# A change to a kernel

A Trainium2 kernel in Tile. Each change is traced through the code before it is run; then its result is given, and at the end why.

## The inputs

From the reference program:

~~~python
D_MODEL = 1024
BATCH = 1
SEQ = 1024
DEPTH = 2
N_META = 16
N_A_LAYERS = DEPTH // 2
N_B_LAYERS = DEPTH - N_A_LAYERS
POOL_WINDOWS = (2, 4, 8, 16)
N_POOL_GROUPS = len(POOL_WINDOWS)
POOL_GROUP_DIM = D_MODEL // N_POOL_GROUPS
HEAD_DIM = 64
N_Q_HEADS = D_MODEL // HEAD_DIM
N_KV_HEADS = max(1, N_Q_HEADS // 8)
GROUP = N_Q_HEADS // N_KV_HEADS
ATTN_DIM = N_Q_HEADS * HEAD_DIM
KV_DIM = N_KV_HEADS * HEAD_DIM
WINDOW = 128
BLOCK = 128
N_BUCKETS = 32
MAX_DISTANCE = 128
D_FF = (((8 * D_MODEL + 2) // 3 + 255) // 256) * 256
EPS = 1e-6
PAD_FRONT = (-N_META) % BLOCK
DEPTH_2 = 1
D_MIX = D_MODEL
D_A = D_MIX // 2
D_B = D_MIX - D_A
HEAD_A = 64
G_A = D_A // HEAD_A
HEAD_B = 64
H_B = D_B // HEAD_B
CHUNK = 128
DECAY_RANK = 64
ICLR_RANK = 64
LN_EPS = 1e-5
GN_EPS = 64e-5
ALPHA = (2 * DEPTH_2) ** 0.25
BETA = (8 * DEPTH_2) ** -0.25
N_COLS_A = 3 * D_A
N_COLS_B = 4 * D_B + DECAY_RANK + ICLR_RANK
N_COLS = N_COLS_A + N_COLS_B
_drawn_inputs = setup_inputs
def setup_inputs(seed=0):
    out = dict(first_inputs(seed))
    for name, value in second_inputs(seed + 1).items():
        if name != "x":
            out[name + "_2"] = value
    return out
def setup_inputs(seed=0):
    import zlib
    import numpy as np
    out = dict(_drawn_inputs(seed))
    spreads = {}
    factors = {'b_k': 24.984,
     'b_q': 3.522,
     'sinks': 8.0,
     'ln_v_g_2': 6.254,
     'ln_v_b_2': 28.554,
     'w_up_2': 4.854,
     'k_k_2': 25.876,
     'gn_g_2': 8.0,
     'gn_b_2': 42.921,
     'ln_b_2': 2.858,
     'b_spatial_2': 3.606}
    for name, (base, spread) in spreads.items():
        noise = np.random.default_rng([zlib.crc32(name.encode()), seed]).standard_normal(out[name].shape)
        drawn = base * np.exp(spread * noise) if base else spread * noise
        out[name] = __import__('jax').numpy.asarray(drawn.astype(out[name].dtype))
    for name, factor in factors.items():
        out[name] = (out[name] * factor).astype(out[name].dtype)
    return out
~~~

## The kernel

This version passes the check below. Parts that the changes do not touch are left out, as marked.

~~~python
import math
from contextlib import ExitStack
import numpy as np
import concourse.bass as bass
import concourse.tile as tile
from concourse import mybir
F32 = mybir.dt.float32
F32R = mybir.dt.float32r
AF = mybir.ActivationFunctionType
ALU = mybir.AluOpType
AX = mybir.AxisListType
PSUM = bass.MemoryType.PSUM
DRAM = bass.MemoryType.DRAM
D = 1024
KT = 8
T = 1024
NM = 16
TM = T + NM
DFF = 2816
NF = DFF // 128
EPS = 1e-6
NEG = -1e30
WINDOWS = (2, 4, 8, 16)
H0 = (((0, 264, 88), (264, 264, 88)), ((528, 512, 128),))
H1 = (((16, 512, 128),), ((528, 512, 128),))
HT = 528
NT = 67
WSETS = 4
ALPHA = 2.0 ** 0.25
LN_EPS = 1e-5
GN_EPS = 64e-5
CDEC = -0.5 * math.exp(-0.5)
# ... lines 33 to 45 left out
VEC, NVEC = _vec_layout()
def _col(v):
    return np.ascontiguousarray(v.reshape(-1, 128).T)
def host_arrays(x, meta_tokens, norm_mix_pre, norm_mix_post, norm_ffn_pre, norm_ffn_post, pool_w,
# ... lines 50 to 57 left out
    a["hs_tok"] = np.concatenate([np.zeros((16, D), np.float32), hs], axis=0)
    wgu = f(w_gate_up).reshape(2, KT, 128, 2, NF, 128)
    a["wgu"] = np.ascontiguousarray(wgu.transpose(0, 4, 3, 2, 1, 5)).reshape(2, 2 * NF, 128, 1024)
    a["wdn"] = np.ascontiguousarray(f(w_down).reshape(2, NF, 128, 1024))
    pw = f(pool_w)[0].reshape(4, 2, 128, 256)
    a["pw"] = np.ascontiguousarray(pw.transpose(2, 0, 1, 3)).reshape(128, 2048)
    cols = {}
    for nm, arr in (("mpre", norm_mix_pre), ("mpost", norm_mix_post), ("fpre", norm_ffn_pre), ("fpost", norm_ffn_post)):
# ... lines 66 to 78 left out
    for nm, arr in (("mu", mu_b_2), ("b_ada", b_ada_2), ("c", c_2), ("w0", w0_2), ("a0", a0_2), ("k_k", k_k_2),
                    ("k_a", k_a_2), ("r_k", r_k_2), ("gn_g", gn_g_2), ("gn_b", gn_b_2), ("lnv_g", ln_v_g_2),
                    ("lnv_b", ln_v_b_2), ("ln_g", ln_g_2), ("ln_b", ln_b_2)):
# ... lines 82 to 93 left out
    for nm, (o, w) in VEC.items():
# ... lines 95 to 97 left out
def const_arrays():
    c = {}
    band = np.zeros((2, 128, 4, 112), np.float32)
    for z in range(2):
        for i, w in enumerate(WINDOWS):
            for t in range(112):
                n = min(t + 1, w) if z == 0 else w
# ... lines 105 to 129 left out
WAIT = {
# ... lines 131 to 135 left out
VECTOR = {
# ... lines 137 to 142 left out
PRIO = 50
PRIO2 = 50
PRIO3 = 60
class Weights:
    def __init__(self, h, l):
        self.h, self.l = h, l
    def at(self, col):
        n = 1024 // len(self.h)
        i, c = col // n, col % n
        return self.h[i][:, c:c + 128], self.l[i][:, c:c + 128]
class K:
    def __init__(self, tc, A, out):
        self.tc, self.nc, self.A, self.out = tc, tc.nc, A, out
        self.t = 0.0
        self.events = set()
        self.res = dict(ring=1)
        self.threads = []
        self.nw = 0
        self.freed = []
        self.last = None
    def spawn(self, gen, prio=1):
        self.threads.append([gen, 0.0 + self.t, prio, None])
    def ready(self, th):
        w = th[3]
# ... lines 167 to 199 left out
    def can(self, th):
        w = th[3]
        return w[1] in self.events if w[0] == "ev" else self.res[w[1]] >= w[2]
    def eng(self, name, i, k):
        return self.nc.vector if VECTOR[name[:2]][i] >> k & 1 else self.nc.gpsimd
    def soon(self, n):
        return self.tc.high_priority(offset=n)
    def mm(self, out, lhsT, rhs, start=True, stop=True):
        n = 1
        for d in out.shape[1:]:
            n *= d
        m = out.shape[0]
        if lhsT.dtype == F32R:
            self.t += max(n / 2.25, 104.0 if m > 64 else 64.0) + 4
        elif m > 64:
            self.t += max(n / 0.6, 213.0)
        else:
            self.t += max(n / 0.87, 93.0 if m > 32 else 50.0)
        self.last = self.nc.tensor.matmul(out, lhsT, rhs, start=start, stop=stop).ins
    def tp(self, out, src, n=128):
        self.t += 107.0
        self.last = self.nc.tensor.transpose(out, src, self.eye[:n, :n]).ins
    def after(self, ins, what=None):
        self.tc.add_manual_dep(ins.ins, (what or self.last).name, mybir.DependencyInfo(mybir.DependencyClass.NoSync, mybir.DependencyReason.SCHED_ONLY), reason="after")
    def load(self, out, src):
        self.after(self.nc.sync.dma_start(out=out, in_=src))
    def mm3(self, ps, units, w, first=True, last=True):
        n = len(units)
        for i, (wt, col, u, v) in enumerate(units):
            a, b = wt.at(col)
            self.mm(ps[:, :w], a, u, first and i == 0, False)
            self.mm(ps[:, :w], a, v, False, False)
            self.mm(ps[:, :w], b, u, False, last and i == n - 1)
        yield 0
    def ht(self, name, dt=F32, shape=(HT,)):
        return self.ap.tile([128, *shape], dt, tag="t", name=name, bufs=NT)
    def tt(self, name, dt=F32):
        return self.ht(name, dt)[:, :512]
    def tiny(self, tag, name, w=8):
        return self.cp.tile([128, w], F32, tag=tag, name=name, bufs=3)
    def pg(self, name):
        return self.ps.tile([128, 512], F32, tag="g", name=name)
    def pss(self, name):
        return self.p2.tile([128, 512], F32, tag="s", name=name)
    def v(self, name, k):
        o, _ = VEC[name]
        return self.vecs[:, o + k:o + k + 1]
    def split_weight(self, src, name, gain=None, halves=False):
        nc = self.nc
        raw = self.wp.tile([128, 1024], F32, tag="wr", name=f"wr_{name}", bufs=2)
        if halves:
            h = [self.ht(f"wh{i}_{name}", F32R, (512,)) for i in range(2)]
            l = [self.ht(f"wl{i}_{name}", F32R, (512,)) for i in range(2)]
            dep = self.last
        else:
            h = [self.wp.tile([128, 1024], F32R, tag="wh", name=f"wh_{name}", bufs=WSETS)]
            l = [self.wp.tile([128, 1024], F32R, tag="wl", name=f"wl_{name}", bufs=WSETS)]
            self.nw += 1
            dep = self.freed[self.nw - WSETS - 1] if self.nw > WSETS else None
        ld = nc.sync.dma_start(out=raw if len(src.shape) == 2 else raw.rearrange("p (f c) -> p f c", f=src.shape[1]), in_=src)
        if dep is not None:
            self.after(ld, dep)
        n = 1024 // len(h)
        for i in range(len(h)):
            r = raw[:, n * i:n * i + n]
            if gain is None:
                nc.scalar.activation(out=h[i], in_=r, func=AF.Copy)
                nc.vector.tensor_tensor(out=l[i], in0=r, in1=h[i].bitcast(F32), op=ALU.subtract)
                continue
            for k in range(KT):
                c, g = slice(128 * k, 128 * k + 128), self.v(gain, k)
                nc.scalar.activation(out=h[i][:, c], in_=r[:, c], func=AF.Copy, scale=g)
                nc.vector.scalar_tensor_tensor(out=l[i][:, c], in0=r[:, c], scalar=g, in1=h[i][:, c].bitcast(F32), op0=ALU.mult, op1=ALU.subtract)
        return Weights(h, l)
    def done(self, n=1):
        self.freed += [self.last] * n
    def xunits(self, w, X, c0, n):
        s = slice(c0 - X["base"], c0 - X["base"] + n)
        return [(w, 128 * k, X["h"][k][:, s], X["l"][k][:, s]) for k in range(KT)]
    def stats_sum(self, sq, chunk, name, eps=EPS):
        _, w, ts = chunk
        ps = self.pss(f"st_{name}")
        for j in range(w // ts):
            self.mm(ps[:ts, j:j + 1], sq[:, j * ts:(j + 1) * ts], self.ones[:, 0:1])
        return self.stats_pow(ps, chunk, name, eps)
    def stats_pow(self, ps, chunk, name, eps):
        nc = self.nc
        _, w, ts = chunk
        nt = w // ts
        with self.soon(PRIO3 if "a0" in name else PRIO2):
            v = self.tiny("stv", f"stv_{name}", 4)
            nc.vector.tensor_scalar(out=v[:ts, :nt], in0=ps[:ts, :nt], scalar1=1.0 / D, scalar2=eps, op0=ALU.mult, op1=ALU.add)
            r = self.tiny("str", f"str_{name}", 4)
            nc.gpsimd.tensor_tensor(out=r[:ts, :nt], in0=v[:ts, :nt], in1=self.nhalf[:ts, :nt], op=ALU.pow)
            dg = self.tt(f"dg_{name}")
            nc.vector.tensor_copy(dg[:ts, :128 * nt].rearrange("p (a b) -> p a b", b=128), r[:ts, :nt].unsqueeze(2).to_broadcast([ts, nt, 128]))
        return dg
    def stats_spread(self, dg, chunk, name):
        _, w, ts = chunk
        pb = self.pss(f"sb_{name}")
        for j in range(w // ts):
            self.tp(pb[:, j * ts:(j + 1) * ts], dg[:ts, 128 * j:128 * j + 128], ts)
        rb = self.ht(f"rb_{name}")
        with self.soon(PRIO3 if "a0" in name else PRIO2):
            self.nc.scalar.activation(out=rb[:, :w], in_=pb[:, :w], func=AF.Copy)
        return rb
    def sq_add(self, acc, src, w, first, eng=None, pool=False):
        nc = self.nc
        if first:
            nc.scalar.activation(out=acc[:, :w], in_=src, func=AF.Square)
            return
        sq = self.tt("sq")
        if pool:
            nc.gpsimd.tensor_tensor(out=sq[:, :w], in0=src, in1=src, op=ALU.mult)
        else:
            nc.scalar.activation(out=sq[:, :w], in_=src, func=AF.Square)
        (eng or nc.gpsimd).tensor_tensor(out=acc[:, :w], in0=acc[:, :w], in1=sq[:, :w], op=ALU.add)
    def finish(self, y, sq, ch, ci, g_post, g_pre, src, dst, X):
        nc = self.nc
        c0, w, _ = ch
        nm = f"{X['name']}_{ci}"
        w_sum, w_spread, w_col, w_x, w_nsum, w_nspread = WAIT[X["name"][:2]]
        if "h" not in X:
            X["h"], X["l"] = [None] * KT, [None] * KT
            X["base"] = c0
        s = slice(c0 - X["base"], c0 - X["base"] + w)
        old = {}
        def fetch(k):
            if k < KT:
                old[k] = self.ht(f"old_{nm}_{k}")[:, :w]
                self.after(nc.sync.dma_start(out=old[k], in_=src[k][:, c0:c0 + w]))
        for k in range(3):
            fetch(k)
        yield w_sum
        dg = self.stats_sum(sq, ch, f"p{nm}")
        yield w_spread
        rb = self.stats_spread(dg, ch, f"p{nm}")
        mod = g_pre == "mod"
        late = not mod and "s" not in X
        sqn = None if mod else self.ht(f"sqn_{nm}")
        for k in range(KT):
            fetch(k + 3)
            hn = y[k][:, s]
            if not late and X["h"][k] is None:
                X["h"][k], X["l"][k] = self.ht(f"xh_{nm}_{k}", F32R), self.ht(f"xl_{nm}_{k}", F32R)
            nc.vector.scalar_tensor_tensor(out=hn, in0=hn, scalar=self.v(g_post, k), in1=rb[:, :w], op0=ALU.mult, op1=ALU.mult)
            self.eng(X["name"], 1, k).tensor_tensor(out=hn, in0=hn, in1=old.pop(k), op=ALU.add)
            nc.sync.dma_start(out=dst[k][:, c0:c0 + w], in_=hn)
            if not mod:
                self.sq_add(sqn, hn, w, k == 0, self.eng(X["name"], 2, k))
            if not late:
                xh, xl = X["h"][k][:, s], X["l"][k][:, s]
                if mod:
                    t = self.tt(f"md_{nm}_{k}")[:, :w]
                    nc.scalar.activation(out=t, in_=hn, func=AF.Identity, scale=self.mod[:, 8 + k:9 + k], bias=self.mod[:, k:k + 1])
                    nc.scalar.activation(out=xh, in_=t, func=AF.Copy)
                    nc.vector.tensor_tensor(out=xl, in0=t, in1=xh.bitcast(F32), op=ALU.subtract)
                else:
                    g = self.v(g_pre, k)
                    nc.scalar.activation(out=xh, in_=hn, func=AF.Copy, scale=g)
                    nc.vector.scalar_tensor_tensor(out=xl, in0=hn, scalar=g, in1=xh.bitcast(F32), op0=ALU.mult, op1=ALU.subtract)
            yield w_col * w
        yield w_x
        if not late:
            self.events.add(f"x{nm}")
        if mod:
            self.events.add(f"s{nm}")
            return
        yield w_nsum
        dg = self.stats_sum(sqn, ch, f"n{nm}")
        yield w_nspread
        sb = self.stats_spread(dg, ch, f"n{nm}")
        if not late:
            X["s"][ci] = sb
            self.events.add(f"s{nm}")
            return
# ... lines 376 to 390 left out
    def mixer0(self, Xs):
        nc, A = self.nc, self.A
        win = [self.ht(f"win{z}")[:, :448] for z in range(2)]
        xs, pwt, wins = [], [], []
        def fetch(j):
            n = 48 if j == 9 else 128
            t = [self.tt(f"xt{j}_{i}") for i in range(2)]
            for i in range(2):
                nc.sync.dma_start(out=t[i][:n], in_=A["hs_tok"][112 * j:112 * j + n, 512 * i:512 * i + 512])
            xs.append(t)
            if j < 2:
                nc.sync.dma_start(out=win[j], in_=A["c_win"][j])
        def scales(j):
            n = 48 if j == 9 else 128
            ss = self.tiny("ss", f"ss{j}", 2)
            for i in range(2):
# ... lines 407 to 411 left out
                else:
                    nc.scalar.activation(out=junk[:n, :512], in_=x, func=AF.Square, accum_out=ss[:n, i:i + 1])
            v = self.tiny("sv", f"sv{j}", 1)
            nc.vector.tensor_scalar(out=v[:n], in0=ss[:n, 0:1], scalar1=ss[:n, 1:2], scalar2=D * EPS, op0=ALU.add, op1=ALU.add)
# ... lines 416 to 418 left out
            nc.vector.tensor_scalar(out=wj[:n, :448], in0=win[j > 0][:n], scalar1=r[:n], scalar2=math.sqrt(D), op0=ALU.mult, op1=ALU.mult)
            wins.append(wj)
        def blocks(a, b):
            for j in range(a, b):
                if j + 2 < 10:
                    fetch(j + 2)
                scales(j)
                if j in (1, 2):
                    pwt.append(self.split_weight(A["pw"][:, 1024 * j - 1024:1024 * j], f"pw{j - 1}"))
                if j == 1:
                    nc.sync.dma_start(out=self.eye, in_=A["c_eye"])
# ... lines 430 to 433 left out
        def band(ch, nm, gi):
            c0, w, _ = ch
            r = []
            for kk in range(2):
                k = 2 * gi + kk
                ph, pl = self.ht(f"ph{nm}_{k}", F32R)[:, :w], self.ht(f"pl{nm}_{k}", F32R)[:, :w]
                ps = self.pss(f"pool{nm}_{k}")
                t = c0
                while t < c0 + w:
                    j, o = t // 112, t % 112
                    n = min(112 - o, c0 + w - t)
                    s = 48 if j == 9 else 128
                    self.mm(ps[:, t - c0:t - c0 + n], xs[j][k // 4][:s, 128 * (k % 4):128 * (k % 4) + 128], wins[j][:s, 112 * gi + o:112 * gi + o + n])
                    t += n
                g = self.v("g_mpre0", k)
                with self.soon(PRIO):
                    nc.scalar.activation(out=ph, in_=ps[:, :w], func=AF.Copy, scale=g)
                    nc.vector.scalar_tensor_tensor(out=pl, in0=ps[:, :w], scalar=g, in1=ph.bitcast(F32), op0=ALU.mult, op1=ALU.subtract)
                r.append((ph, pl))
            return r
        def product(y, ch, nm, s, gi, sp, sq):
            w = ch[1]
            for m in range(2):
                units = []
                for kk in range(2):
                    wi = 2 * gi + kk
                    units.append((pwt[wi // 4], 256 * (wi % 4) + 128 * m, *sp[kk]))
                po = self.pg(f"po{nm}_{gi}_{m}")
                yield from self.mm3(po, units, w)
                mt = 2 * gi + m
                if len(y) == mt:
                    y.append(self.ht(f"y0{nm[0]}_{mt}"))
                o = y[mt][:, s]
                nc.scalar.activation(out=o, in_=po[:, :w], func=AF.Copy, scale=self.v("pool_scale", mt))
                self.sq_add(sq, o, w, mt == 0, self.eng("a0", 0, mt), pool=mt % 4 == 3)
        def second_half():
            yield ("ev", "xa0A_1")
            yield 10000
            for j in range(5, 10):
                blocks(j, j + 1)
                yield 6000
            yield 9000
            ch, y, sq = H0[1][0], [], self.ht("sqy0_10")
            for i in range(2):
                sp = []
                for k in range(2):
                    sp.append(band(ch, "10", 2 * i + k))
                    yield 9000
                yield ("acq", "ring", 1)
                pwt[i] = self.split_weight(A["pw"][:, 1024 * i:1024 * i + 1024], f"pw{i}B")
                for k in range(2):
                    yield from product(y, ch, "10", slice(0, ch[1]), 2 * i + k, sp[k], sq)
                self.done()
                self.res["ring"] += 1
            self.spawn(self.finish(y, sq, ch, 0, "g_mpost0", "g_fpre0", A["xT"], self.hsd[0], Xs[1]))
        y = []
        for ci, ch in enumerate(H0[0]):
            nm = f"0{ci}"
            s = slice(ch[0] - H0[0][0][0], ch[0] - H0[0][0][0] + ch[1])
            sq = self.ht(f"sqy0_{nm}")
            sp = band(ch, nm, 0)
            for gi in range(4):
                nx = band(ch, nm, gi + 1) if gi < 3 else None
                yield from product(y, ch, nm, s, gi, sp, sq)
                sp = nx
            self.spawn(self.finish(y, sq, ch, ci, "g_mpost0", "g_fpre0", A["xT"], self.hsd[0], Xs[0]))
        self.done(2)
        self.spawn(second_half())
    def ffn(self, layer, X, chunks, tail, size=4):
        nc, A = self.nc, self.A
        nm = X["name"]
        base = chunks[0][0]
        acc = [None] * KT
        hid = {}
        def up(f):
            yield ("acq", "ring", 1)
            ws = {}
            def product(i, ci):
                c0, w, _ = chunks[ci]
                if ci == 0:
                    ws[i] = self.split_weight(A["wgu"][layer, 2 * f + i], f"{'gu'[i]}{nm}_{f}")
                p = self.pg(f"p{'gu'[i]}{nm}_{f}_{ci}")
                yield from self.mm3(p, self.xunits(ws[i], X, c0, w), w)
                if ci == len(chunks) - 1:
                    self.done()
                return p
            for ci, (c0, w, _) in enumerate(chunks):
                if f == 0:
                    yield ("ev", f"x{nm}_{ci}")
                pg = yield from product(0, ci)
                pu = yield from product(1, ci)
                if f == 0 and "s" in X:
                    yield ("ev", f"s{nm}_{ci}")
                g, u = self.tt("fg")[:, :w], self.tt("fu")[:, :w]
                o = slice(c0 - base, c0 - base + w)
                if "s" in X:
                    sb = X["s"][ci][:, :w]
                    with self.soon(PRIO):
                        nc.vector.tensor_tensor(out=g, in0=pg[:, :w], in1=sb, op=ALU.mult)
                        nc.scalar.activation(out=g, in_=g, func=AF.Silu)
                        nc.vector.tensor_tensor(out=u, in0=pu[:, :w], in1=sb, op=ALU.mult)
                    nc.vector.tensor_tensor(out=g, in0=g, in1=u, op=ALU.mult)
                else:
                    with self.soon(PRIO):
                        nc.scalar.activation(out=u, in_=pg[:, :w], func=AF.Tanh, scale=0.5)
                        nc.vector.scalar_tensor_tensor(out=g, in0=u, scalar=1.0, in1=pg[:, :w], op0=ALU.add, op1=ALU.mult)
                        nc.vector.scalar_tensor_tensor(out=g, in0=pu[:, :w], scalar=0.5, in1=g, op0=ALU.mult, op1=ALU.mult)
                if ci == 0:
                    hh, hl = hid[f] = [self.ht(f"h{n}{nm}_{f}", F32R) for n in "hl"]
                nc.scalar.activation(out=hh[:, o], in_=g, func=AF.Copy)
                nc.vector.tensor_tensor(out=hl[:, o], in0=g, in1=hh[:, o].bitcast(F32), op=ALU.subtract)
            self.res["ring"] += 1
        def add(m, ch, p, first):
            if acc[m] is None:
                acc[m] = self.ht(f"acc{nm}_{m}")
            o = acc[m][:, ch[0] - base:ch[0] - base + ch[1]]
            with self.soon(PRIO):
                if first:
                    nc.scalar.activation(out=o, in_=p[:, :ch[1]], func=AF.Copy)
                else:
                    nc.vector.tensor_tensor(out=o, in0=p[:, :ch[1]], in1=o, op=ALU.add)
            return o
        def down(fs, end=False):
            n = 8 // len(fs)
            sq = {}
            for mp in range(0, KT, n):
                yield ("acq", "ring", 1)
                src = A["wdn"][layer, fs[0]:fs[-1] + 1, :, 128 * mp:128 * (mp + n)].rearrange("f p c -> p f c")
                w = self.split_weight(src, f"d{nm}_{fs[0]}_{mp}")
                for m in range(mp, mp + n):
                    for ci, ch in enumerate(chunks):
                        c = slice(ch[0] - base, ch[0] - base + ch[1])
                        p = self.pg(f"pd{nm}_{fs[0]}_{m}_{ci}")
                        yield from self.mm3(p, [(w, 128 * (n * i + m - mp), hid[f][0][:, c], hid[f][1][:, c]) for i, f in enumerate(fs)], ch[1])
                        o = add(m, ch, p, fs[0] == 0)
                        if end:
                            if m == 0:
                                sq[ci] = self.ht(f"sqf{nm}_{ci}")
                            with self.soon(PRIO):
                                self.sq_add(sq[ci], o, ch[1], m == 0, self.eng(tail[-1]["name"], 0, m))
                self.done()
                self.res["ring"] += 1
            if end:
                for ci, ch in enumerate(chunks):
                    self.spawn(self.finish(acc, sq[ci], ch, ci, *tail))
        f = 0
        groups = []
        while f < NF:
            groups.append(list(range(f, min(f + size, NF))))
            f += size
        for f in groups[0]:
            yield from up(f)
        for g0, g1 in zip(groups, groups[1:]):
            yield from up(g1[0])
            yield from down(g0)
            for f in g1[1:]:
                yield from up(f)
        yield from down(groups[-1], True)
    def attention(self, h, X, Xn):
        nc, A, xp = self.nc, self.A, self.xp
        kh, kl, vt = self.kh, self.kl, self.vt
        q0, nq, _ = H1[h][0]
        nm = X["name"]
        if h == 0:
            yield ("ev", "at0")
        for ci in range(len(H0[h])):
            yield ("ev", f"s{nm}_{ci}")
        b8, pad, sink, rd = self.b8, self.pad, self.sink, self.rd
        vT = self.ht(f"vT{h}")
        if h == 0:
            vT0 = xp.tile([128, 128], F32, tag="vT0", name="vT0")
            for t in (kh, kl):
# ... lines 606 to 613 left out
        def kv_out(which, p, ch):
            c0, w, _ = ch
            o = slice(kb + c0, kb + c0 + w)
            if which == 0:
                t = self.tt("kvt")[:, :w]
                nc.vector.tensor_scalar(out=t, in0=p[:, :w], scalar1=0.125, scalar2=b8, op0=ALU.mult, op1=ALU.add)
                nc.scalar.activation(out=kh[:, o], in_=t, func=AF.Copy)
                nc.vector.tensor_tensor(out=kl[:, o], in0=t, in1=kh[:, o].bitcast(F32), op=ALU.subtract)
            else:
                nc.scalar.activation(out=vT[:, c0 - X["base"]:c0 - X["base"] + w], in_=p[:, :w], func=AF.Identity, bias=self.v("b_v", 0))
        for which, n2 in enumerate("kv"):
            yield ("acq", "ring", 1)
            w2 = self.split_weight(A["wkv"][which], f"{n2}{h}", "g_kv")
            for ch in H0[h]:
                p = self.pg(f"p{n2}_{ch[0]}")
                yield from self.mm3(p, self.xunits(w2, X, ch[0], ch[1]), ch[1])
                kv_out(which, p, ch)
            self.done()
# ... lines 632 to 634 left out
        for i in range(8):
            yield ("acq", "ring", 1)
            w2 = self.split_weight(A["wq"][i], f"q{i}{h}", "g_mpre1")
            p = self.pg(f"pq{i}{h}")
            yield from self.mm3(p, self.xunits(w2, X, q0, nq), nq)
            self.done()
            self.res["ring"] += 1
# ... lines 642 to 645 left out
        p = self.pss(f"pvt{h}")
        for j, src in enumerate(blocks[:4]):
            self.tp(p[:, 128 * j:128 * j + 128], src)
        j0 = 0 if h == 0 else 1
        nc.scalar.activation(out=vt[:, j0:j0 + 4], in_=p.rearrange("p (a b) -> p a b", b=128), func=AF.Copy)
# ... lines 651 to 654 left out
        def q_tiles(i):
            bias = xp.tile([128, 2, 256], F32, tag="bias", name=f"bias{i}{h}", bufs=2)
            src = bass.AP(tensor=rd.tensor, offset=127 + i * 128 * 384, ap=[[383, 128], [8 * 128 * 384, 2], [1, 256]])
            self.load(bias, src)
            qh, ql = self.ht(f"qh{i}{h}", F32R)[:, :nq], self.ht(f"ql{i}{h}", F32R)[:, :nq]
            t = qf[i][:, :nq]
            nc.scalar.activation(out=qh, in_=t, func=AF.Copy)
            nc.vector.tensor_tensor(out=ql, in0=t, in1=qh.bitcast(F32), op=ALU.subtract)
            qs[i] = (qh, ql, bias)
            qf[i] = None
        def cut(i):
            oh[i], ol[i] = self.ht(f"oh{i}{h}", F32R)[:, :nq], self.ht(f"ol{i}{h}", F32R)[:, :nq]
            o = o_t[i][:, :nq]
            nc.scalar.activation(out=oh[i], in_=o, func=AF.Copy)
            nc.vector.tensor_tensor(out=ol[i], in0=o, in1=oh[i].bitcast(F32), op=ALU.subtract)
        def attend(j):
            for n in range(j, 16, NTH):
# ... lines 672 to 677 left out
                l = xp.tile([128, 2, 2, 256], F32, tag="l", name=f"l{nm}", bufs=3)
                m = self.tiny("am", f"am{nm}", 4)
                pq = [self.pss(f"qk{nm}_{e}") for e in range(2)]
                for bb in range(2):
# ... lines 682 to 684 left out
                    masked = h == 0 and b == 0
                    for x, (u, v) in enumerate(((qh, kh), (qh, kl), (ql, kh))):
                        for e in range(2):
                            pa = slice(64 * e, 64 * e + 64)
                            self.mm(pq[e][:, 256 * bb:256 * bb + 256], u[pa, qsl], v[pa, ks], x == 0, x == 2 and not masked)
                    if masked:
                        for e in range(2):
                            self.mm(pq[e][:, :256], self.ones[64 * e:64 * e + 1, :], pad[64 * e:64 * e + 1, :], False, True)
                for bb in range(2):
                    for e in range(2):
# ... lines 695 to 747 left out
        NTH = 3
# ... lines 749 to 760 left out
        O = dict(h=oh, l=ol, base=q0)
        y = []
        sq = self.ht(f"sqo{h}")
        for m in range(8):
            yield ("acq", "ring", 1)
            w2 = self.split_weight(A["wo"][m], f"wo{m}{h}")
            p = self.pg(f"po{m}{h}")
            yield from self.mm3(p, self.xunits(w2, O, q0, nq), nq)
            self.done()
            self.res["ring"] += 1
            y.append(self.ht(f"yo{m}{h}"))
            o = y[m][:, :nq]
            nc.scalar.activation(out=o, in_=p[:, :nq], func=AF.Identity, bias=self.v("b_o", m))
# ... lines 774 to 776 left out
    def biases(self):
        nc, A, xp = self.nc, self.A, self.xp
        self.b8 = self.cp.tile([128, 1], F32, name="b8")
        nc.vector.tensor_scalar(out=self.b8, in0=self.v("b_k", 0), scalar1=0.125, scalar2=None, op0=ALU.mult)
        hot = xp.tile([128, 512], F32, tag="bias", name="hot", bufs=2)[:32, :384]
        self.after(nc.scalar.dma_start(out=hot, in_=A["c_hot"]))
        relb = self.cp.tile([32, 16], F32, name="relb")
        self.after(nc.scalar.dma_start(out=relb, in_=A["rel_bias"]))
        band = xp.tile([128, 512], F32, tag="bias", name="band", bufs=2)[:16, :384]
        self.after(nc.scalar.dma_start(out=band, in_=A["c_band"]))
        self.pad = xp.tile([65, 256], F32, tag="pad", name="pad")
        for e in range(2):
            self.after(nc.scalar.dma_start(out=self.pad[64 * e:64 * e + 1], in_=A["c_pad"]))
        self.sink = self.cp.tile([128, 16], F32, name="sink")
        self.after(nc.scalar.dma_start(out=self.sink, in_=A["sinks"].to_broadcast([128, 16])))
# ... lines 792 to 795 left out
        self.rd = self.dp.tile([16, 128, 384], F32, name="reld")
        nc.scalar.dma_start(out=self.rd, in_=band.unsqueeze(1).to_broadcast([16, 128, 384]))
    def modulation(self):
        nc, A = self.nc, self.A
        yield 60000
        yield from self.biases()
        self.mod = self.cp.tile([128, 24], F32, name="mod")
        sc = self.cp.tile([128, 8], F32, name="silu_c")
        o, _ = VEC["c"]
        nc.scalar.activation(out=sc, in_=self.vecs[:, o:o + 8], func=AF.Silu)
        md = self.dp.tile([6, 512], F32, name="modd")
        for i in range(3):
            acc = self.xp.tile([128, 1024], F32, tag="l", name=f"moda{i}", bufs=3)
            for k in range(8):
                raw = self.xp.tile([128, 1024], F32, tag="l", name=f"ada{k}_{i}", bufs=3)
                self.after(nc.scalar.dma_start(out=raw, in_=A["w_ada"][k, i]))
                if k == 0:
                    nc.vector.tensor_scalar(out=acc, in0=raw, scalar1=sc[:, k:k + 1], scalar2=None, op0=ALU.mult)
                else:
                    nc.vector.scalar_tensor_tensor(out=acc, in0=raw, scalar=sc[:, k:k + 1], in1=acc, op0=ALU.mult, op1=ALU.add)
                yield 9000
            for j in range(2):
                ps = self.pss(f"mod{i}{j}")
                self.mm(ps[0:1, :], self.ones[:, 0:1], acc[:, 512 * j:512 * j + 512])
                row = self.tt(f"modr{i}{j}")
                nc.scalar.activation(out=row[0:1, :], in_=ps[0:1, :], func=AF.Copy)
                nc.scalar.dma_start(out=md[2 * i + j:2 * i + j + 1, :], in_=row[0:1, :])
        nc.scalar.dma_start(out=self.mod, in_=md.rearrange("a (b p) -> p (a b)", p=128))
        o, n = VEC["b_ada"]
        nc.vector.tensor_tensor(out=self.mod, in0=self.mod, in1=self.vecs[:, o:o + n], op=ALU.add)
        nc.vector.tensor_scalar(out=self.mod[:, 8:16], in0=self.mod[:, 8:16], scalar1=1.0, scalar2=None, op0=ALU.add)
        self.events.add("at0")
    def consts2(self):
        nc, A, rp = self.nc, self.A, self.rp
        def ld(name, key, shape):
            t = rp.tile(shape, F32, name=name, bufs=1)
            nc.sync.dma_start(out=t, in_=A[key])
            return t
# ... lines 834 to 836 left out
        d = rp.tile([128, 29], F32, name="derived", bufs=1)
        o, _ = VEC["mu"]
        nc.vector.tensor_scalar(out=d[:, 0:17], in0=self.vecs[:, o:o + 17], scalar1=-1.0, scalar2=1.0, op0=ALU.mult, op1=ALU.add)
        o, _ = VEC["k_a"]
        nc.vector.tensor_scalar(out=d[:, 17:21], in0=self.vecs[:, o:o + 4], scalar1=-1.0, scalar2=1.0, op0=ALU.mult, op1=ALU.add)
        o, _ = VEC["w0"]
# ... lines 843 to 847 left out
        self.shp = rp.tile([128, 17], F32, name="shp", bufs=1)
    def gemm2(self, src, h, X, name):
        c0, n, _ = H1[h][0]
        yield ("acq", "ring", 1)
        w = self.split_weight(src, name)
        p = self.pg(f"p{name}")
        yield from self.mm3(p, self.xunits(w, X, c0, n), n)
        self.done()
        self.res["ring"] += 1
        return p
# ... lines 858 to 876 left out
    def gmlp_gemm(self, which, m, h, X):
        nc, rp = self.nc, self.rp
        n2 = f"g{'uvg'[which]}{m}{h}"
        p = yield from self.gemm2(self.A["win"][4 * which + m], h, X, n2)
        t = self.tt(f"s{n2}")
        if which < 2:
            nc.scalar.activation(out=t, in_=p, func=AF.Gelu_apprx_tanh)
        else:
            nc.scalar.activation(out=t, in_=p, func=AF.Tanh, scale=0.5)
            nc.vector.scalar_tensor_tensor(out=t, in0=t, scalar=1.0, in1=p, op0=ALU.add, op1=ALU.mult)
        nc.sync.dma_start(out=self.gd[h][which, m], in_=t)
        self.events.add(n2)
    def gmlp(self, h, ms=range(4)):
        nc = self.nc
        for m in ms:
            nm = f"{m}_{h}"
            yield ("ev", f"gv{m}{h}")
            yield ("ev", f"gu{m}{h}")
            yield ("ev", f"gg{m}{h}")
            yield ("acq", "TG"[h], 6)
# ... lines 897 to 902 left out
            for e in range(2):
                self.mm(pc[64 * e:64 * e + 64, :128], self.ones[:, :64], wsp[:, e])
            C = wc[:, 256:384]
            for e in range(2):
# ... lines 907 to 921 left out
            sq = self.tt(f"gq{nm}")
            nc.scalar.activation(out=sq, in_=xc, func=AF.Square)
            sm2 = self.tiny("gs2", f"gs2{nm}")
            nc.vector.reduce_sum(out=sm2, in_=sq.rearrange("p (a d) -> p a d", d=64), axis=AX.X)
# ... lines 926 to 946 left out
    def rwkv(self, p, h):
        nc, rp = self.nc, self.rp
        nm = f"{p}_{h}"
# ... lines 950 to 962 left out
        wup = rp.tile([128, 128], F32, tag="wup", name=f"wup{nm}", bufs=2)
        self.load(wup, self.A["wup"][:, pr])
        sq = tl("kq")
        nc.scalar.activation(out=sq, in_=k, func=AF.Square, scale=self.v("k_k", p))
        yield 7500
        pz, pa = self.pss(f"zw{nm}"), self.pss(f"za{nm}")
# ... lines 969 to 974 left out
        for c in range(8):
            Lc = L[:, 64 * c:64 * c + 64]
            nc.vector.tensor_tensor_scan(out=Lc, data0=self.ones[:, :64], data1=Lc, initial=0.0, op0=ALU.mult, op1=ALU.add)
        nc.scalar.activation(out=E, in_=L, func=AF.Exp)
        nc.scalar.activation(out=L, in_=L, func=AF.Exp, scale=-1.0)
        nc.vector.tensor_scalar(out=a, in0=a, scalar1=0.5, scalar2=0.5, op0=ALU.mult, op1=ALU.add)
        ps = self.pss(f"kt{nm}")
# ... lines 982 to 995 left out
        if own:
            AR = [tl(f"AR{g}_", 2, 4, 64) for g in range(2)]
        else:
            yield ("acq", "AR", 1)
            AR = [rp.tile([128, 2, 4, 64], F32, tag="AR", name=f"AR{g}_{nm}", bufs=6) for g in range(2)]
        BK = [tl(f"BK{par}_", 4, 2, 64) for par in range(2)]
# ... lines 1002 to 1007 left out
        pcol = rp.tile([128, 8], F32, tag="pcol", name=f"pcol{nm}", bufs=3)
# ... lines 1009 to 1021 left out
        W = [[tl(f"W{e}{g}_", 4, 128) for g in range(2)] for e in range(2)]
# ... lines 1023 to 1025 left out
        for g in range(2):
            pq = [self.pss(f"A{nm}_{g}{e}") for e in range(2)]
            for e in range(2):
                for j in range(4):
                    c = 4 * g + j
                    pe = slice(64 * e, 64 * e + 64)
                    self.mm(pq[e][:, 128 * j:128 * j + 128], BK[c % 2][pe, c // 2].rearrange("p s t -> p (s t)"), AR[g][pe, :, j])
            for e, ps in enumerate(pq):
                p4 = ps.rearrange("p (c r x) -> p r c x", r=2, x=128)
                for par in range(2):
# ... lines 1036 to 1042 left out
        nd = self.dp.tile([64, 256], F32, name=f"nd{nm}")
# ... lines 1044 to 1048 left out
        sm3 = lambda n2: rp.tile([64, 16, 16], F32, tag=n2, name=f"{n2}{nm}", bufs=1)
# ... lines 1050 to 1057 left out
        for src, dst, n2 in ((Xm, Un, "ud"), (pd, Tn, "td")):
            ud = self.dp.tile([64, 256], F32, name=f"{n2}{nm}")
            nc.sync.dma_start(out=ud, in_=src.rearrange("p a b -> p (a b)"))
            dv = dst.rearrange("p (q t) -> p q t", t=64)
            for par in range(2):
# ... lines 1063 to 1073 left out
        HV = [tl(f"HV{par}_", 4, 2, 64) for par in range(2)]
        ps = self.pss(f"vt{nm}")
# ... lines 1076 to 1089 left out
        F = [tl(f"F{g}_", 2, 2, 128) for g in range(2)]
        pf = []
        for g in range(2):
            ps = self.pss(f"F{nm}_{g}")
            p4 = ps.rearrange("p (c e x) -> p c e x", e=2, x=128)
            for j in range(2):
                self.tp(p4[:, j, :, 0:64], AR[g][:, 0, 2 * j:2 * j + 2].rearrange("p c t -> p (c t)"))
            pf.append((ps, p4))
        yield 2000
        for g in range(2):
# ... lines 1100 to 1114 left out
        def units(fn):
            for e in range(2):
                for cp in range(4):
                    for par in range(2):
                        fn(e, cp, par, slice(64 * par, 64 * par + 64))
        v4 = lambda ps: ps.rearrange("p (e c t) -> p e c t", e=2, t=64)
        U, Tm = v4(Un), v4(Tn)
        ps = self.pss(f"P1{nm}")
# ... lines 1123 to 1134 left out
        ps = self.pss(f"P2{nm}")
# ... lines 1136 to 1143 left out
        ps = self.pss(f"U6{nm}")
# ... lines 1145 to 1151 left out
        G = Tn.rearrange("p (c e t) -> p c e t", e=2, t=64)
# ... lines 1153 to 1167 left out
        QM = [tl(f"QM{par}_", 4, 128) for par in range(2)]
# ... lines 1169 to 1181 left out
        S = rp.tile([128, 9, 64], F32, tag="S", name=f"S{nm}", bufs=2)
# ... lines 1183 to 1197 left out
        if h == 0:
            s0 = rp.tile([128, 64], F32, name=f"S0_{p}", bufs=1)
# ... lines 1200 to 1202 left out
        py = [self.pss(f"y{nm}_{e}") for e in range(2)]
# ... lines 1204 to 1222 left out
        yq = self.tt(f"yq{nm}")
        nc.scalar.activation(out=yq, in_=yt, func=AF.Square)
        v8 = self.tiny("v8", f"v8{nm}")
        nc.vector.reduce_sum(out=v8, in_=yq.rearrange("p (a d) -> p a d", d=64), axis=AX.X)
# ... lines 1227 to 1232 left out
        ps = self.pss(f"yo{nm}")
# ... lines 1234 to 1239 left out
        self.after(nc.sync.dma_start(out=sg, in_=self.qd[h][12 + p]))
# ... lines 1241 to 1271 left out
    def cut(self, t, name):
        nc = self.nc
        x = [self.ht(f"oc{i}{name}", F32R)[:, :512] for i in range(2)]
        nc.scalar.activation(out=x[0], in_=t, func=AF.Copy)
        nc.vector.tensor_tensor(out=x[1], in0=t, in1=x[0].bitcast(F32), op=ALU.subtract)
        return x
    def fetch_od(self, k, h):
        t = self.ht(f"or{k}_{h}")[:, :512]
        self.after(self.nc.sync.dma_start(out=t, in_=self.od[h][k]))
        return t
    def out_first(self):
        nc, A = self.nc, self.A
        for k in range(KT):
            yield ("ev", f"od{k}_0")
        yield ("acq", "T", 28)
        hl = []
        for k in range(KT):
            hl.append(self.cut(self.fetch_od(k, 0), f"{k}_0"))
        yield 6000
        y, ysum = [], self.ht("ysum0")[:, :512]
        for m in range(KT):
            yield ("acq", "ring", 1)
            w = self.split_weight(A["wout"][m], f"wo2{m}_0")
            p = self.pg(f"po2{m}_0")
            yield from self.mm3(p, [(w, 128 * k, *hl[k]) for k in range(KT)], 512)
            self.done()
            self.res["ring"] += 1
            t, o = self.ht(f"xr{m}_0")[:, :512], self.ht(f"yo2{m}_0")[:, :512]
            self.after(nc.sync.dma_start(out=t, in_=self.hsd[3][m, :, NM:NM + 512]))
            with self.soon(PRIO):
                nc.scalar.activation(out=o, in_=p, func=AF.Copy, scale=self.mod[:, 16 + m:17 + m])
            nc.vector.scalar_tensor_tensor(out=o, in0=t, scalar=ALPHA, in1=o, op0=ALU.mult, op1=ALU.add)
            y.append((m, o))
            if m:
                nc.gpsimd.tensor_tensor(out=ysum, in0=y[0][1] if m == 1 else ysum, in1=o, op=ALU.add)
        self.res["T"] += 16
        self.spawn(self.final(y, 0, 512, ysum, 12))
    def out_second(self):
        nc, A = self.nc, self.A
        ms = (4, 6, 7, 5, 0, 1, 2, 3)
        hl, w = [], {}
        yield ("acq", "T", 18)
        for k in range(7):
            yield ("ev", f"od{k}_1")
            hl.append(self.cut(self.fetch_od(k, 1), f"{k}_1"))
        yield ("acq", "T", 16)
        for i, m in enumerate(ms):
            w[m] = self.split_weight(A["wout"][m], f"wo2{m}_1", halves=i >= 4)
        yield 3782
        ysum = self.ht("ysum1")
        yt = [self.ht(f"yo2{m}_1") for m in range(KT)]
        for c in (0, 256):
            y, st = [], {}
            units = lambda m, q: [(w[m], 128 * k, hl[k][0][:, c:c + 256], hl[k][1][:, c:c + 256]) for k in q]
            ps = {}
            if c == 0:
                for m in ms[:3]:
                    ps[m] = self.pg(f"po2{m}_1_{c}")
                    yield from self.mm3(ps[m], units(m, range(7)), 256, True, False)
                yield ("ev", "od7_1")
                with self.soon(PRIO):
                    hl.append(self.cut(self.fetch_od(7, 1), "7_1"))
            for i, m in enumerate(ms):
                if m in ps:
                    p = ps[m]
                    yield from self.mm3(p, units(m, (7,)), 256, False, True)
                else:
                    p = self.pg(f"po2{m}_1_{c}")
                    yield from self.mm3(p, units(m, range(KT)), 256)
                t = self.ht(f"xr{m}_1_{c}")[:, :256]
                self.after(nc.sync.dma_start(out=t, in_=self.hsd[3][m, :, NM + 512 + c:NM + 768 + c]))
# ... lines 1343 to 1346 left out
                with self.soon(PRIO):
                    nc.scalar.activation(out=o, in_=p[:, :256], func=AF.Copy, scale=self.mod[:, 16 + m:17 + m])
                    nc.vector.scalar_tensor_tensor(out=o, in0=t, scalar=ALPHA, in1=o, op0=ALU.mult, op1=ALU.add)
                y.append((m, o))
                if i:
                    nc.gpsimd.tensor_tensor(out=s, in0=y[0][1] if i == 1 else s, in1=o, op=ALU.add)
# ... lines 1353 to 1356 left out
    def tail_step(self, i, m, p, t, o, y, ysum, st):
        nc = self.nc
        gate = self.mod[:, 16 + m:17 + m]
        buf = lambda tag: self.ht(f"tail_{tag}")[:, :256]
        def add(k):
# ... lines 1362 to 1364 left out
            s = st["q"][:, 256 * (k % 2):256 * (k % 2) + 256]
            nc.scalar.activation(out=s, in_=z, func=AF.Square)
            if k == 0:
                st["z"], st["s"] = z, s
# ... lines 1369 to 1379 left out
        else:
            with self.soon(100):
                nc.vector.scalar_tensor_tensor(out=t, in0=t, scalar=ALPHA, in1=st["c"], op0=ALU.mult, op1=ALU.subtract)
                nc.vector.scalar_tensor_tensor(out=o, in0=p[:, :256], scalar=gate, in1=t, op0=ALU.mult, op1=ALU.add)
        y.append((m, o))
        if i == 3:
            pc = self.pss("cl")
            self.mm(pc[:, :256], self.ones, ysum)
            st["c"] = buf("k")
            nc.scalar.activation(out=st["c"], in_=pc[:, :256], func=AF.Copy, scale=1.0 / 384)
# ... lines 1390 to 1396 left out
    def tail_end(self, y, st):
        nc = self.nc
        ch = (0, 256, 128)
        pm, pv = self.pss("ml")[:, :256], self.pss("vl")[:, :256]
        self.mm(pm, self.ones, st["z"], True, False)
        self.mm(pm, self.ones, y[6][1], False, False)
        self.mm(pv, self.ones, st["s"], True, False)
        sq67 = self.ht("sql67")
        s = [sq67[:, 256 * k:256 * k + 256] for k in (0, 1)]
        for k in (0, 1):
            nc.scalar.activation(out=s[k], in_=y[6 + k][1], func=AF.Square)
        self.mm(pv, self.ones, s[0], False, False)
        self.mm(pm, self.ones, y[7][1], False, True)
        self.mm(pv, self.ones, s[1], False, True)
        sq, mean = self.tt("vl2"), self.tt("mean768")
# ... lines 1412 to 1423 left out
    def final(self, y, c0, n, ysum, held=0):
# ... lines 1425 to 1430 left out
        sq = self.tt(f"sql{c0}")
# ... lines 1432 to 1439 left out
    def ln_out(self, y, dg, c0, n):
        nc = self.nc
        rb = self.stats_spread(dg, (0, n, 128), f"ln{c0}")[:, :n]
        for i, (m, x) in enumerate(y):
            if c0 == 768 and i in (2, 5):
                nc.gpsimd.tensor_tensor(out=x, in0=x, in1=rb, op=ALU.mult)
                nc.scalar.activation(out=x, in_=x, func=AF.Identity, bias=self.v("ln_b", m), scale=self.v("ln_g", m))
            else:
                nc.vector.scalar_tensor_tensor(out=x, in0=x, scalar=self.v("ln_g", m), in1=rb, op0=ALU.mult, op1=ALU.mult)
                nc.scalar.activation(out=x, in_=x, func=AF.Identity, bias=self.v("ln_b", m))
            nc.sync.dma_start(out=self.out[m, :, c0:c0 + n], in_=x)
    def main(self):
        nc, tc, A = self.nc, self.tc, self.A
        X = {n + e: dict(name=n + e) for n in ("a0", "b0", "a1", "b1") for e in "AB"}
        X["a0A"]["s"] = {}
        self.xp = self.cx.enter_context(tc.tile_pool(name="mix", bufs=1))
        self.kh, self.kl = [self.xp.tile([128, 640], F32R, tag=n, name=n) for n in ("kh", "kl")]
        self.vt = self.xp.tile([128, 640], F32, tag="vt", name="vt").rearrange("p (a b) -> p a b", b=128)
# ... lines 1458 to 1466 left out
    def attentions(self, X):
        yield from self.attention(0, X["b0A"], X["a1A"])
        yield from self.attention(1, X["b0B"], X["a1B"])
        self.cx.close()
        self.rp = self.cx.enter_context(self.tc.tile_pool(name="rw", bufs=1))
        self.consts2()
        self.S0 = {}
        self.res.update(early=1, AR=3, S=2, T=NT - 52)
        self.spawn(self.out_first(), -1)
        yield from self.second(0, X["b1A"])
    def build(self):
        nc, tc = self.nc, self.tc
        with ExitStack() as ctx:
            P = lambda name, bufs, c=ctx, **k: c.enter_context(tc.tile_pool(name=name, bufs=bufs, **k))
# ... lines 1481 to 1489 left out
            self.vecs = cp.tile([128, NVEC], F32, name="vecs")
            self.eye = cp.tile([128, 128], F32, name="eye")
            self.ones = cp.tile([128, 128], F32, name="ones")
            nc.vector.memset(self.ones, 1.0)
            self.nhalf = cp.tile([128, 8], F32, name="nhalf")
            nc.vector.memset(self.nhalf, -0.5)
            self.hsd = [self.dp.tile([KT, 128, TM], F32, name=f"hsd{i}") for i in range(4)]
            self.od = [self.dp.tile([KT, 128, 512], F32, name=f"od{h}") for h in range(2)]
            self.qd = [self.dp.tile([17, 128, 512], F32, name=f"qd{h}") for h in range(2)]
            self.gd = [self.dp.tile([3, 4, 128, 512], F32, name=f"gd{h}") for h in range(2)]
            self.spawn(self.main(), 0)
            self.run()
IN_ORDER = ["xT", "hs_tok", "wgu", "wdn", "pw", "vecs", "wkv", "wq", "wo", "sinks", "rel_bias", "w_ada", "win", "wout", "wup", "wsp", "bsp",
            "c_win", "c_eye", "c_hot", "c_band", "c_pad", "c_m64", "c_blk", "c_caus"]
def kernel(**inputs):
# ... lines 1505 to 1509 left out
    arrays, A = {}, {}
    for name in IN_ORDER:
        arrays[f"in_{name}_dram"] = a[name]
        A[name] = nc.dram_tensor(f"in_{name}_dram", a[name].shape, F32, kind="ExternalInput").ap()
    out = nc.dram_tensor("out_0_dram", (KT, 128, T), F32, kind="ExternalOutput").ap()
# ... lines 1515 to 1520 left out
~~~

## The check

Each version is built for the chip and then run in the instruction-level simulator with its race detector on. The run must end, and the outputs must be finite and agree with the reference within bounds. A version can fail by a data race, a semaphore race, a deadlock, NaN or inf, wrong values, a read of memory that it has not written, or a refusal by the build. The simulator fills memory that was never written with NaN and refuses most reads of bytes that still belong to an earlier tile. Tile gives a tile its slot at its first write; tiles of one tag take their slots in the order in which the code first writes them, while other ready work may be reordered; a deadlock over slots is found when the kernel is built. The race detector takes semaphore waits and drains, with what follows from them, as order. Queue order serves between TensorE's matmuls and transposes, except in the row-tile case below; on another engine it does not order a compute instruction's write after an earlier compute instruction's read, whatever the distance. It also counts as data races, when nothing orders them, two engines on one PSUM bank and 32-partition quadrant, reads included; two matmuls from different row tiles of one tiling mode into one bank and quadrant; and two Pool instructions in which different Q7 cores both read or both write the same 16 partitions, the cores being counted from each operand's start partition. A wait on an engine's compute instruction covers its earlier compute instructions. Most reads of SBUF or PSUM bytes last written under another tensor's name are refused, padding included.

## Change 1, to the kernel above

~~~diff
--- before.py
+++ after.py
@@ -255,7 +255,7 @@
             h = [self.wp.tile([128, 1024], F32R, tag="wh", name=f"wh_{name}", bufs=WSETS)]
             l = [self.wp.tile([128, 1024], F32R, tag="wl", name=f"wl_{name}", bufs=WSETS)]
             self.nw += 1
-            dep = self.freed[self.nw - WSETS - 1] if self.nw > WSETS else None
+            dep = self.freed[self.nw - WSETS - 1] if self.nw > WSETS else self.last
         ld = nc.sync.dma_start(out=raw if len(src.shape) == 2 else raw.rearrange("p (f c) -> p f c", f=src.shape[1]), in_=src)
         if dep is not None:
             self.after(ld, dep)
@@ -279,8 +279,10 @@
     def stats_sum(self, sq, chunk, name, eps=EPS):
         _, w, ts = chunk
         ps = self.pss(f"st_{name}")
+        sqs = sq if isinstance(sq, list) else [sq]
         for j in range(w // ts):
-            self.mm(ps[:ts, j:j + 1], sq[:, j * ts:(j + 1) * ts], self.ones[:, 0:1])
+            for i, q in enumerate(sqs):
+                self.mm(ps[:ts, j:j + 1], q[:, j * ts:(j + 1) * ts], self.ones[:, 0:1], i == 0, i == len(sqs) - 1)
         return self.stats_pow(ps, chunk, name, eps)
     def stats_pow(self, ps, chunk, name, eps):
         nc = self.nc
@@ -305,6 +307,10 @@
         return rb
     def sq_add(self, acc, src, w, first, eng=None, pool=False):
         nc = self.nc
+        if isinstance(acc, list):
+            acc.append(self.ht("sqk")[:, :w])
+            nc.scalar.activation(out=acc[-1], in_=src, func=AF.Square)
+            return
         if first:
             nc.scalar.activation(out=acc[:, :w], in_=src, func=AF.Square)
             return
@@ -336,7 +342,7 @@
         rb = self.stats_spread(dg, ch, f"p{nm}")
         mod = g_pre == "mod"
         late = not mod and "s" not in X
-        sqn = None if mod else self.ht(f"sqn_{nm}")
+        sqn = None if mod else [] if X["name"] == "a0A" else self.ht(f"sqn_{nm}")
         for k in range(KT):
             fetch(k + 3)
             hn = y[k][:, s]
@@ -490,7 +496,7 @@
         for ci, ch in enumerate(H0[0]):
             nm = f"0{ci}"
             s = slice(ch[0] - H0[0][0][0], ch[0] - H0[0][0][0] + ch[1])
-            sq = self.ht(f"sqy0_{nm}")
+            sq = []
             sp = band(ch, nm, 0)
             for gi in range(4):
                 nx = band(ch, nm, gi + 1) if gi < 3 else None
@@ -505,23 +511,24 @@
         base = chunks[0][0]
         acc = [None] * KT
         hid = {}
-        def up(f):
+        def up(*fs):
             yield ("acq", "ring", 1)
             ws = {}
-            def product(i, ci):
+            def product(f, i, ci):
                 c0, w, _ = chunks[ci]
                 if ci == 0:
-                    ws[i] = self.split_weight(A["wgu"][layer, 2 * f + i], f"{'gu'[i]}{nm}_{f}")
+                    ws[f, i] = self.split_weight(A["wgu"][layer, 2 * f + i], f"{'gu'[i]}{nm}_{f}")
                 p = self.pg(f"p{'gu'[i]}{nm}_{f}_{ci}")
-                yield from self.mm3(p, self.xunits(ws[i], X, c0, w), w)
+                yield from self.mm3(p, self.xunits(ws[f, i], X, c0, w), w)
                 if ci == len(chunks) - 1:
                     self.done()
                 return p
-            for ci, (c0, w, _) in enumerate(chunks):
+            for ci, f in [(ci, f) for ci in range(len(chunks)) for f in fs]:
+                c0, w, _ = chunks[ci]
                 if f == 0:
                     yield ("ev", f"x{nm}_{ci}")
-                pg = yield from product(0, ci)
-                pu = yield from product(1, ci)
+                pg = yield from product(f, 0, ci)
+                pu = yield from product(f, 1, ci)
                 if f == 0 and "s" in X:
                     yield ("ev", f"s{nm}_{ci}")
                 g, u = self.tt("fg")[:, :w], self.tt("fu")[:, :w]
@@ -581,7 +588,9 @@
         while f < NF:
             groups.append(list(range(f, min(f + size, NF))))
             f += size
-        for f in groups[0]:
+        n = len(chunks)
+        yield from up(*range(n))
+        for f in groups[0][n:]:
             yield from up(f)
         for g0, g1 in zip(groups, groups[1:]):
             yield from up(g1[0])
~~~

### Trace

1. The hunks, in order.
 a. `split_weight`: for the first four whole weights (`self.nw <= WSETS`) `dep` becomes `self.last` instead of `None`; this is an ordering edge on the `raw` DMA.
 b. `stats_sum`: `sq` may be a list; one matmul per list item goes into the column `ps[:ts, j:j + 1]` of a tag "s" bank, with start/stop flags.
 c. `sq_add`: with a list it appends a new tag "t" tile "sqk" and squares into it on ScalarE.
 d. `finish`: `sqn` is `[]` for "a0A".
 e. `mixer0`: `sq = []` for the two chunks of `H0[0]`.
 f. `ffn.up(*fs)`: several f values in one call, `ws` keyed `[f, i]`, loop order chunk outside and f inside.
 g. The first group starts with `up(*range(n))`, then `groups[0][n:]`.

2. Hunk a. Can the edge close a cycle? `self.last` is the most recent PE instruction already issued in code order, so it precedes the DMA; `if dep is not None` covers the case before any matmul. The edge is `NoSync` and `SCHED_ONLY`, so it removes no wait. From the fifth weight on, `self.freed[self.nw - WSETS - 1]` is used as before. Closed by the guard line.

3. Hunk b, first chunk: w = 264, ts = 88, so j = 0, 1, 2, and the list holds 8 items. For j = 0: i = 0 start, i = 1..6 neither, i = 7 stop; then j = 1 starts in the same bank. Does the second start destroy column 0? The Trainium skill's PSUM page says that a first matmul clears the written-bits of the whole bank on the quadrants it touches, not the data, and that only groups open at the same time suffer. Group j = 0 has received its last addition before group j = 1 begins, and matmuls run in program order. The columns keep their sums. The output `ps[:88]` and the stationary operand `q[:, 88 columns]` agree in shape; all is F32. The three non-list callers get `[sq]`, hence start = stop = True. Closed.

4. Hunks c and e. `sq_add(sq, o, w, mt == 0, ..., pool=mt % 4 == 3)` runs for mt = 0..7, appending one tile each time. Each is written over `[:, :264]` before `stats_sum` reads `q[:, j * 88:(j + 1) * 88]`, whose last end is 264. The read range equals the written range. `finish` is spawned after all four gi, so the list has 8 items when it is read. Closed by `acc.append(...)` followed by the activation into `acc[-1]`.

5. Hunk d. In `finish` for "a0A", `sq_add(sqn, hn, w, ...)` fills 8 items over k = 0..7 and `stats_sum(sqn, ...)` reads them; `X["a0A"]["s"] = {}` makes `late` false, so the path returns after `X["s"][ci] = sb`. `second_half` keeps a real tile, `self.ht("sqy0_10")`. Closed.

6. Slots of tag "t" (NT = 67). The growth is up to 7 live tiles per sum, held until the sum's matmuls. Live counts depend on the interleaving in `run` and `ready`, which are left out, as is part of `mixer0`. The total cannot be formed, and nothing printed shows an excess.

7. Hunk f, weights. For "a0A", `n = len(chunks)` = 2, so the call is `up(0, 1)`. pw0 and pw1 took nw = 1, 2 and `self.done(2)` filled `freed[0]` and `freed[1]`. The four new weights take nw = 3, 4, 5, 6; nw = 5 reads `freed[0]` and nw = 6 reads `freed[1]`, both present. The four "wh" slots then hold g0, u0, g1, u1, with pw0 and pw1 past their last reads. While the call waits for `xa0A_1` it holds the ring; `finish` for chunk 1 takes no ring, and `second_half` waits for the same event before taking it. No cycle here. `done()` is called on the last chunk in the order g0, u0, g1, u1, the allocation order.

8. Hunk f, events. The trips are (ci, f) = (0, 0), (0, 1), (1, 0), (1, 1). The x and s events of a chunk are awaited at f = 0, which comes before f = 1 of the same chunk, so `X["s"][ci]` exists on each trip. Closed.

9. Hunk f, the hidden tiles. The unchanged lines are `if ci == 0:` then `hh, hl = hid[f] = [self.ht(f"h{n}{nm}_{f}", F32R) for n in "hl"]`, followed by `nc.scalar.activation(out=hh[:, o], in_=g, func=AF.Copy)` and the `hl` subtraction. Do `hh` and `hl` follow f in the new order?
 - Trip (0, 0): `hid[0]` created, `hh` = hid[0][0], columns 0:264 written.
 - Trip (0, 1): `hid[1]` created, `hh` = hid[1][0], columns 0:264 written.
 - Trip (1, 0): ci is 1, so no assignment; `hh` is still hid[1][0]. f = 0's second chunk goes to columns 264:528 of hid[1].
 - Trip (1, 1): `hh` is still hid[1][0]; columns 264:528 of hid[1] are overwritten with f = 1's values, which are the right ones for it.
 
 The result is that columns 264:528 of both tiles of `hid[0]` have no writer. In the old order one call served a single f, so `hh` stayed the right tile over both chunks.

10. Does anything read those columns? `down(groups[0])` with fs beginning at 0 builds `(w, ..., hid[f][0][:, c], hid[f][1][:, c])` for each chunk; for ci = 1, `c = slice(264, 528)`. At m = 0, ci = 1, i = 0, `mm3` issues `self.mm(ps[:, :w], a, u, ...)` with u = hid[0][0][:, 264:528]. No other printed line writes `hid[0]`. The slot belongs to tag "t", through which earlier tiles have passed in `mixer0`, so its bytes there are either another tile's or never written. Both are refused; a NaN from untouched memory would be the same read.

11. Hunk g elsewhere. With one chunk, `up(*range(1))` is `up(0)`, and the rest of the group follows; `hh` matches f. The defect is confined to the two-chunk FFN "a0A".

12. Weighing. Steps 2 to 5, 7 and 8 close; step 6 leaves slot pressure open without evidence of a fault. Step 9 is certain on every schedule, because it lies in the Python trace itself, and step 10 gives the first reader. The forecast is a refused read of the unwritten second-chunk columns of `hid[0]` in the first `down` of "a0A".

Verdict before the run: it reads memory that it has not written, or goes out of bounds (chance of passing: 3 in 100).

### Result

The version read memory that it had not written, or went out of bounds.

~~~text
RuntimeError: Attempt to read data for sbuf tensor hha0A_0_825 (id: 188) accessed memory that's uninitialized
~~~

## Trying a fix

Step 9 found it: the message names `hha0A_0_825`, the "h" tile made for `hid[0]` of "a0A", whose columns 264:528 lose their writer once `hh` stays bound to f = 1; step 10 gives the reader. The repair has to rebind `hh, hl` from `hid[f]` on every trip, for both tiles.

~~~diff
--- before.py
+++ after.py
@@ -547,5 +547,6 @@
                         nc.vector.scalar_tensor_tensor(out=g, in0=pu[:, :w], scalar=0.5, in1=g, op0=ALU.mult, op1=ALU.mult)
                 if ci == 0:
-                    hh, hl = hid[f] = [self.ht(f"h{n}{nm}_{f}", F32R) for n in "hl"]
+                    hid[f] = [self.ht(f"h{n}{nm}_{f}", F32R) for n in "hl"]
+                hh, hl = hid[f]
                 nc.scalar.activation(out=hh[:, o], in_=g, func=AF.Copy)
                 nc.vector.tensor_tensor(out=hl[:, o], in0=g, in1=hh[:, o].bitcast(F32), op=ALU.subtract)
~~~

On trips (1, 0) and (1, 1) the pair now comes from `hid[0]` and `hid[1]`, so each tile receives both column ranges from its own f before `down` reads it. No tile is added and the tile order stays. What remains is step 6: the square lists hold up to seven more tag "t" tiles per sum, and the left-out lines hide the total. The run got through building and into simulation, which weighs against a slot deadlock; wrong values could still have been hidden. Chance of passing: 90 in 100.

The patched version passed the check.

The pass confirms that the rebinding gives both tiles of `hid[0]` their second-chunk columns, and that the slots and values of the whole version hold in the simulator; it was not run on a chip. The patch cures the fault, adds no order and gives up no part of the change. The first hunk was not tested alone, so its benefit is not proven. No other printed place needs mending.

## Why change 1 failed

The deciding rule is the check's: most reads of memory that was never written are refused, this matmul's among them. Before the change one f per `up` call protected these lines, since the pair bound on the first chunk was still that f's on the second. By the code a chip is harmed too: the matmul would take whatever bytes the slot holds, and f = 0's second-chunk result is lost (not run).

The trace in hindsight. The forecast was right. Step 9 decided it, by running the four trips and finding `hh` still bound to f = 1 on trip (1, 0); step 10 found the likely reader, which the message does not name.

One count in step 3 is not borne out by the printed code: "The three non-list callers get `[sq]`". The printed calls of `stats_sum` are two, both in `finish`, and each may pass a list or a tile; other calls would lie in left-out lines.

Step 10 left open whether the bytes were another tile's or never written; the message says uninitialized. Steps 6 and 7 rested partly on the left-out scheduling in `run` and `ready`; the pass of the patched version settles the slot doubt of step 6 for the simulator, and bears out the accumulation of step 3 there.

To carry over. When a loop over chunks is widened to interleave several items, check each name bound only on the first chunk: on later chunks it still holds the last item's tile unless it is looked up again per item.
